# A change to a kernel

A Trainium2 kernel in raw Bass. Each change is traced through the code before it is run; then its result is given, and at the end why.

## The inputs

From the reference program:

~~~python
D_MODEL = 1024
BATCH = 1
SEQ = 1024
DEPTH = 1
CHUNK = 64
D_MIX = D_MODEL
D_CONV = D_MIX // 2
CONV_GROUPS = 8
CONV_WIDTH = 31
HEAD_DIM = 64
N_HEADS = (D_MIX - D_CONV) // HEAD_DIM
N_KV = 2
GROUP = N_HEADS // N_KV
WINDOW = 128
WINDOW_CHUNKS = WINDOW // CHUNK
IN_COLS = 2 * D_CONV + N_HEADS * HEAD_DIM + 2 * N_KV * HEAD_DIM
N_EXPERTS = 32
TOP_K = 4
D_FF = D_MODEL
SWIGLU_LIMIT = 7.0
SWIGLU_ALPHA = 1.702
EXPERT_BLOCK = 128
EPS = 1e-5
kernel_name = "hybrid_conformer_swa_sink_moe_block"
_drawn_inputs = setup_inputs
def setup_inputs(seed: int = 0) -> dict:
    key = jax.random.key(seed)
    ks = jax.random.split(key, 20)
    f32 = jnp.float32
    nrm = lambda k, shape, s: jax.random.normal(k, shape, f32) * s
    return {
        "x": nrm(ks[0], (BATCH, SEQ, D_MODEL), 1.0),
        "norm1_g": 1.0 + nrm(ks[1], (D_MODEL,), 0.02),
        "w_in": nrm(ks[2], (D_MODEL, IN_COLS), D_MODEL ** -0.5),
        "conv_w": nrm(ks[3], (CONV_WIDTH, D_CONV), CONV_WIDTH ** -0.5),
        "conv_b": nrm(ks[4], (D_CONV,), 0.02),
        "conv_ln_g": 1.0 + nrm(ks[5], (D_CONV,), 0.02),
        "conv_ln_b": nrm(ks[6], (D_CONV,), 0.02),
        "q_norm_g": 1.0 + nrm(ks[7], (HEAD_DIM,), 0.02),
        "k_norm_g": 1.0 + nrm(ks[8], (HEAD_DIM,), 0.02),
        "sinks": nrm(ks[9], (N_HEADS,), 1.0),
        "w_out": nrm(ks[10], (D_MIX, D_MODEL), D_MIX ** -0.5),
        "norm2_g": 1.0 + nrm(ks[11], (D_MODEL,), 0.02),
        "router_w": nrm(ks[12], (D_MODEL, N_EXPERTS), D_MODEL ** -0.5),
        "router_b": nrm(ks[13], (N_EXPERTS,), 0.01),
        "w1": nrm(ks[14], (N_EXPERTS, D_MODEL, 2 * D_FF), D_MODEL ** -0.5),
        "b1": nrm(ks[15], (N_EXPERTS, 2 * D_FF), 0.02),
        "w2": nrm(ks[16], (N_EXPERTS, D_FF, D_MODEL), D_FF ** -0.5),
        "b2": nrm(ks[17], (N_EXPERTS, D_MODEL), 0.02),
    }
def setup_inputs(seed=0):
    import zlib
    import numpy as np
    out = dict(_drawn_inputs(seed))
    spreads = {}
    factors = {'q_norm_g': 6.055, 'k_norm_g': 3.577, 'sinks': 4.121, 'b1': 5.498, 'b2': 6.289}
    for name, (base, spread) in spreads.items():
        noise = np.random.default_rng([zlib.crc32(name.encode()), seed]).standard_normal(out[name].shape)
        drawn = base * np.exp(spread * noise) if base else spread * noise
        out[name] = __import__('jax').numpy.asarray(drawn.astype(out[name].dtype))
    for name, factor in factors.items():
        out[name] = (out[name] * factor).astype(out[name].dtype)
    return out
~~~

## The kernel

This version passes the check below. Parts that the changes do not touch are left out, as marked.

~~~python
from contextlib import ExitStack
import numpy as np
import concourse.bass as bass
from concourse import mybir
P = 128
SEQ, D = 1024, 1024
NT = SEQ // P
KD = D // P
D_CONV, WIDTH = 512, 31
CT = D_CONV // P
PAD = WIDTH - 1
HD, NH, NKV = 64, 8, 2
GROUP = NH // NKV
QKV = NH * HD + 2 * NKV * HD
CHUNK = 64
WIN = 3 * CHUNK
NE, TOPK, FF = 32, 4, 1024
MT = FF // P
SLOTS = 256
WIDTHS = [128, 136, 144, 152, 176, 192, 256]
TQ = 64
QMAX = NE + SEQ * TOPK // SLOTS
ROW = D + NE
LIMIT, ALPHA, EPS = 7.0, 1.702, 1e-5
NEG = -1.0e30
HALF = 512
BANK_PAIRS = ((0, 2), (1, 3))
def hybrid_block(nc, x, norm1_g, w_in, conv_w, conv_b, conv_ln_g, conv_ln_b, q_norm_g, k_norm_g, sinks,
                 w_out, norm2_g, router_w, router_b, w1, b1, w2, b2, out):
    f32, bf16, i32, u32 = mybir.dt.float32, mybir.dt.bfloat16, mybir.dt.int32, mybir.dt.uint32
    ALU, ACT, AX = mybir.AluOpType, mybir.ActivationFunctionType, mybir.AxisListType
    ds = bass.ds
    x2 = x.rearrange("b s d -> (b s) d")
    out2 = out.rearrange("b s d -> (b s) d")
    rows_d = nc.dram_tensor("token_rows", [SEQ, ROW], f32, kind="Internal").ap()
    with ExitStack() as ctx:
        ctx.enter_context(nc.allow_non_contiguous_dma(reason="small constants"))
        def sb(name, shape, dt=f32):
            return ctx.enter_context(nc.sbuf_tensor(name, shape, dt))
        def sem(name):
            return ctx.enter_context(nc.semaphore(name))
        KW = 256
        arena = sb("arena", [P, 184 * KW + 192])
        def part(kib, *shape):
            at = int(kib * KW)
            n = int(np.prod(shape))
            flat = arena[:, at:at + n]
            if len(shape) == 1:
                return flat
            if len(shape) == 2:
                return flat.rearrange("p (a b) -> p a b", a=shape[0])
            return flat.rearrange("p (a b c) -> p a b c", a=shape[0], b=shape[1])
        w1_sb = part(0, KD, 2 * FF)
        w2_sb = part(64, MT, D)
        xT = part(96, KD, SLOTS)
        act = part(104, MT, SLOTS)
        yT = part(112, KD, SLOTS)
        g1 = part(120, 2, SLOTS)
        sg = part(122, 2, SLOTS)
        l1 = part(124, 2, SLOTS)
        tt = part(126, 2, SLOTS)
        gath = part(128, 2, ROW)
        ytok = part(144.5, 2, D)
        zeros = part(140, D)[0:2, :]
        onehot = part(152.5, 1024).bitcast(bf16).rearrange("p (t s) -> p t s", t=NT)
        qs = part(0, QKV - NKV * HD)
        sq = part(2.5, QKV - NKV * HD)
        qn = part(5, GROUP + 1, NKV, HD)
        qT = part(7.5, GROUP, P)
        S = part(9.5, NH, WIN)
        prob = part(15.5, NH, SLOTS)
        PTc = part(23.5, NH, P)
        PTp = part(27.5, NH, CHUNK)
# ... lines 74 to 100 left out
        tri_b = sb("tri_b", [P, P], bf16)
        iota_s = sb("iota_s", [P, SLOTS], bf16)
        iota_e = sb("iota_e", [P, NE])
        tokcode = sb("tokcode", [P, NT, 2], bf16)
        tokid = sb("tokid", [P, NT])
        qcol = sb("qcol", [P, 1])
# ... lines 107 to 148 left out
        r8 = sb("r8", [P, NT])
        idf = sb("idf", [P, 4])
        idx_next = sb("idx_next", [P, 2], i32)
        first_rows = sb("first_rows", [2, 2], i32)
# ... lines 153 to 158 left out
        def col(c):
            return cols[:, c:c + 1]
        bank = [ctx.enter_context(nc.psum_tensor(f"bank{b}", [P, HALF], f32)) for b in range(8)]
        x_in = [sem(f"x_in{t}") for t in range(NT)]
# ... lines 163 to 196 left out
        y_mm, yT_ev, yt_mm, yt_ev = sem("y_mm"), sem("yT_ev"), sem("yt_mm"), sem("yt_ev")
        added = [sem(f"added{i}") for i in range(2)]
        pool_past = sem("pool_past")
        dve_own, act_own, pool_own, dve_loop = sem("dve_own"), sem("act_own"), sem("pool_own"), sem("dve_loop")
        N_ROWS, N_SMALL = 10, 4
        ATTN = range(NT)
        EARLY, UNITS = 2, 2 * CT
        def unit_of(s):
            return EARLY + s if EARLY + s < UNITS else None
        block = ctx.enter_context(nc.Block())
        def store_rows(sp, t):
            sp.wait_ge(h_ready, t + 1)
            sp.dma_start(out2[t * P:(t + 1) * P, :], hb[:, t % 4, :]).then_inc(h_out[t % 4], 16)
            sp.wait_ge(gate_ready, t + 1)
            if t == NT - 1:
                sp.wait_ge(v_ready, 1)
            sp.dma_start(rows_d[t * P:(t + 1) * P, :], vrow[:, t % 2, :]).then_inc(row_out[t % 2], 16)
        def expert(w, e):
            return w[e] if isinstance(e, int) else w[ds(e, 1), :, :].rearrange("e a b -> (e a) b")
        def load_w1(sp, c, e):
            src = expert(w1, e)
            for side in range(2):
                lo = side * FF + c * HALF
                sp.dma_start(w1_sb[:, :, lo:lo + HALF],
                             src[:, lo:lo + HALF].rearrange("(k p) n -> p k n", p=P)).then_inc(w1_in[c], 16)
        def load_w2(sp, c, e):
            src = expert(w2, e)
            sp.dma_start(w2_sb[:, :, c * HALF:(c + 1) * HALF],
                         src[:, c * HALF:(c + 1) * HALF].rearrange("(k p) n -> p k n", p=P)).then_inc(w2_in[c], 16)
        def load_b2(sp, e):
            src = b2[e:e + 1, :] if isinstance(e, int) else b2[ds(e, 1), :]
            sp.dma_start(b2_rows, src.to_broadcast([P, D])).then_inc(b2_in, 16)
        @block.sync
        def _(sp):
            def rows(v, n):
                return v.rearrange("(r c) -> r c", r=n)
            as_rows = [(rows30[0:8, :], rows(norm1_g, 8)), (rows30[8:16, :], rows(norm2_g, 8)),
                       (rows30[16:20, :], rows(conv_b, 4)), (rows30[20:24, :], rows(conv_ln_g, 4)),
# ... lines 235 to 290 left out
        def mixed_bank(t):
            return 6 if t == 0 else 2 * (t % 2)
        def older_bank(s):
            return 5 if s == NT - 1 else 2
        def o_bank(s):
            return 4 if s == NT - 1 else 3
        def gather(pool, n):
            pool.wait_ge(idx_ready, n)
            pool.sem_inc(pool_past, 1)
            for h in range(2):
                pool.indirect_dma_start(out=gath[:, h, :], out_offset=None, in_=rows_d,
                                        in_offset=bass.IndirectOffsetOnAxis(ap=idx_next[:, h:h + 1], axis=0)
                                        ).then_inc(gath_in[h], 16)
        def add_rows(pool, h, rows):
            n = rows.shape[0]
            pool.indirect_dma_start(out=out2, out_offset=bass.IndirectOffsetOnAxis(ap=idx_cur[0:n, h:h + 1], axis=0),
                                    in_=rows, in_offset=None, compute_op=ALU.add).then_inc(added[h], 16)
        @block.gpsimd
        def _(pool):
            own = [0]
            def link(ins):
                own[0] += 1
                ins.then_inc(pool_own, 1)
                pool.wait_ge(pool_own, own[0])
            def rsqrt_mean(dst, src, n, done):
                w = src.shape[-1]
                link(pool.tensor_scalar(src, src, 1.0 / n, EPS, ALU.mult, ALU.add))
                pool.tensor_tensor(dst, src, mhalf[:, 0:w], ALU.pow).then_inc(done, 1)
# ... lines 319 to 333 left out
            link(pool.memset(prob, 0.0))
            for dst, pattern, cm in ((iota_s[:], [[1, SLOTS]], 0), (iota_e[:], [[1, NE]], 0),
                                     (tokcode[:, :, 0], [[1, NT]], 0), (tokcode[:, :, 1], [[0, NT]], 1),
                                     (tokid[:], [[P, NT]], 1), (qcol[:], [[0, 1]], 1),
                                     (iota_c[:], [[1, P]], 0), (given[:], [[SLOTS, P // NE], [0, NE]], 0)):
                link(pool.iota(dst, pattern=pattern, base=0, channel_multiplier=cm,
                               allow_small_or_imprecise_dtypes=True))
# ... lines 341 to 344 left out
            def glu(i):
                pool.wait_ge(glu_ev, 2 * (i + 1))
                c, h = divmod(i, 2)
                pool.tensor_tensor(zT[:, c, PAD + h * HALF:PAD + (h + 1) * HALF], sigb[:, i % 2, :],
                                   valb[:, i % 2, :], ALU.mult).then_inc(z_ready, 1)
            def qk_rsqrt(s):
                pool.wait_ge(hss, s + 1)
                if s >= 1:
                    pool.wait_ge(qn_ready, s)
                rsqrt_mean(rs[:, 1, 0:10], ss[:, 1, 0:10], HD, hrs)
# ... lines 355 to 360 left out
                if s + 1 < NT:
                    qk_rsqrt(s + 1)
                if unit_of(s) is not None:
                    glu(unit_of(s))
            for h in range(2):
                pool.wait_ge(lvar, h + 1)
                pool.tensor_tensor(lnr[:, h, :], lnv[:, h, :], mhalf[:, 0:NT // 2], ALU.pow).then_inc(lrs, 1)
            for t in range(NT):
                pool.wait_ge(h_sq, t + 1)
                rsqrt_mean(rs[:, 2, t:t + 1], ss[:, 2, t:t + 1], D, h_rs)
            for i in range(2):
                pool.wait_ge(row_out[i], 16 * (NT // 2))
            gather(pool, 1)
            for i in range(4):
                pool.wait_ge(h_out[i], 16 * (NT // 4))
            link(pool.memset(zeros, 0.0))
            for i in range(2):
                pool.indirect_dma_start(out=out2, out_offset=bass.IndirectOffsetOnAxis(ap=first_rows[:, i:i + 1], axis=0),
                                        in_=zeros, in_offset=None, compute_op=ALU.add).then_inc(added[i], 16)
            pool.wait_ge(tab_ready, 1)
            n_pass = pool.value_load(tabI[0:1, 3 * TQ:3 * TQ + 1], min_val=NE, max_val=QMAX)
            with pool.Fori(0, n_pass) as q:
                over = pool.value_load(tabI[0:1, ds(q + TQ, 1)])
                pool.wait_ge(cur_ready, q + 1)
                pool.wait_ge(xt_mm, q * 4 + 4)
                gather(pool, q + 2)
                pool.wait_ge(y_ready, q + 1)
                for i in range(2):
                    pool.wait_ge(added[i], q * 16 + 16)
                pool.sem_inc(pool_past, 1)
                add_rows(pool, 0, ytok[:, 0, :])
                with pool.If(over < 1):
                    add_rows(pool, 1, zeros)
                with pool.Else():
                    add_rows(pool, 1, ytok[:, 1, :])
            for i in range(2):
                pool.wait_ge(added[i], n_pass * 16 + 16)
        def act_pass(a, q, over):
            q8 = a.snap(q * 8)
            q2 = a.snap(q * 2)
            for m in range(MT):
                a.wait_ge(g1_ready, q8 + m + 1)
                a.wait_ge(sg_free, q8 + m + 1)
                a.activation(sg[:, m % 2, :], g1[:, m % 2, :], ACT.Sigmoid, scale=ALPHA).then_inc(sg_ready, 1)
            def take_yT(d):
                a.wait_ge(y_mm, q8 + d + 1)
                a.activation(yT[:, d, :], bank[2 + d % 2][:, 0:SLOTS], ACT.Copy).then_inc(yT_ev, 1)
            def take_y(b):
                a.wait_ge(yt_mm, q2 + b + 1)
                if b == 0:
                    a.wait_ge(cur_ready, q + 1)
                    for i in range(2):
                        a.wait_ge(added[i], q * 16 + 16)
                lo = b * HALF
                a.activation(ytok[:, 0, lo:lo + HALF], bank[4 + b][:], ACT.Copy, scale=gate_cur[:, 0:1])
                a.activation(ytok[:, 1, lo:lo + HALF], bank[7][:], ACT.Copy, scale=gate_cur[:, 1:2]
                             ).then_inc(yt_ev, 1)
            def take_rows(b):
                a.wait_ge(yt_mm, q2 + b + 1)
                a.sem_inc(y_mm, KD // 2)
                if b == 0:
                    a.wait_ge(cur_ready, q + 1)
                    for i in range(2):
                        a.wait_ge(added[i], q * 16 + 16)
                a.activation(ytok[:, 0, b * HALF:(b + 1) * HALF], bank[4 + b][:], ACT.Copy,
                             scale=gate_cur[:, 0:1]).then_inc(yt_ev, 1)
                a.sem_inc(yT_ev, KD // 2)
# ... lines 428 to 438 left out
        def _(a):
            own = [0]
            def link(ins):
                own[0] += 1
                ins.then_inc(act_own, 1)
                a.wait_ge(act_own, own[0])
            def rows(v, n):
                return v.rearrange("(r c) -> r c", r=n)
            small = [(rows_b1, b1.rearrange("e (m c) -> (e m) c", c=P).rearrange("(g r) c -> r g c", r=P)),
                     (rw[:], router_w.rearrange("(k p) e -> p k e", p=P)),
# ... lines 449 to 451 left out
            def square_x(t):
                a.wait_ge(x_in[t], 16)
                if t >= 1:
                    a.wait_ge(xss, t)
                a.activation(sqx, xin[:, t, :], ACT.Square, accum_out=ss[:, 0, t:t + 1]).then_inc(xss, 1)
            def take_uT(g):
                h, k = divmod(g, KD)
                a.wait_ge(ut_mm, g + 1)
                a.activation(uT[:, k, h * HALF:(h + 1) * HALF], bank[6][:], ACT.Copy, scale=col(G1 + k)
                             ).then_inc(ut_act, 1)
# ... lines 462 to 472 left out
            def take_gate(i, src):
                if i >= 2:
                    a.wait_ge(z_ready, i - 1)
                a.activation(sigb[:, i % 2, :], src[:], ACT.Sigmoid).then_inc(glu_ev, 1)
            def take_val(i, src):
                a.activation(valb[:, i % 2, :], src[:], ACT.Copy).then_inc(glu_ev, 1)
            def tap_zero(i):
                c, h = divmod(i, 2)
                a.wait_ge(z_ready, i + 1)
                a.activation(cT[:, c, h * HALF:(h + 1) * HALF], zT[:, c, h * HALF:(h + 1) * HALF], ACT.Identity,
                             scale=col(CW + c * WIDTH), bias=col(CB + c)).then_inc(first_tap, 1)
# ... lines 484 to 488 left out
            def take_q(s):
                a.wait_ge(q_mm, s + 1)
                a.activation(qs[:, 0:HALF], bank[4][:], ACT.Copy)
                a.activation(sq[:, 0:HALF], bank[4][:], ACT.Square).then_inc(q_ev, 1)
            def take_kv(s):
                a.wait_ge(kv_mm, s + 1)
                if s >= 1:
                    a.wait_ge(qn_ready, s)
                a.activation(qs[:, HALF:HALF + P], bank[5][:, 0:P], ACT.Copy)
                a.activation(sq[:, HALF:HALF + P], bank[5][:, 0:P], ACT.Square)
                a.activation(vv[:, s, :], bank[5][:, P:2 * P], ACT.Copy).then_inc(kv_ev, 1)
            def take_qT(s):
                a.wait_ge(qt_mm, s + 1)
                a.activation(qT, bank[6][:].rearrange("p (j q) -> p j q", j=GROUP), ACT.Copy, scale=col(QG))
                a.activation(kT[:, CHUNK + s * P:CHUNK + (s + 1) * P], bank[7][:, 0:P], ACT.Copy, scale=col(KG)
                             ).then_inc(qt_ev, 1)
# ... lines 505 to 517 left out
            def exps(s):
                a.wait_ge(m_ready, s + 1)
                if s >= 1:
                    a.wait_ge(pt_mm, 3 * s)
                for h in range(NH):
                    a.activation(prob[:, h, CHUNK:], S[:, h, :], ACT.Exp, bias=nmx[:, h:h + 1],
                                 accum_out=den[:, h:h + 1])
                a.activation(es[:], sd[:], ACT.Exp).then_inc(e_ready, 1)
            def normalize(s):
                a.wait_ge(e_ready, s + 1)
                a.wait_ge(rden_ready, s + 1)
                for h in range(NH):
                    p_ = prob[:, h, CHUNK:]
                    last = a.activation(p_, p_, ACT.Copy, scale=rden[:, h:h + 1])
                last.then_inc(p_ready, 1)
            def take_PT(s):
                for g in range(NKV):
                    a.wait_ge(pt_mm, 3 * s + g + 1)
                    a.activation(PTc[:, g * GROUP:(g + 1) * GROUP, :],
                                 bank[g][:].rearrange("p (j q) -> p j q", j=GROUP), ACT.Copy).then_inc(pt_ev, 1)
                a.wait_ge(pt_mm, 3 * s + 3)
                a.activation(PTp, bank[older_bank(s)][:].rearrange("p (j q) -> p j q", j=NH), ACT.Copy
                             ).then_inc(pt_ev, 1)
            def take_o(s):
                a.wait_ge(o_mm, s + 1)
                a.activation(aT[:, :, s * P:(s + 1) * P], bank[o_bank(s)][:].rearrange("p (j q) -> p j q", j=GROUP), ACT.Copy
                             ).then_inc(o_ev, 1)
            def squares(h):
                if h == 1:
                    a.wait_ge(var_mm, 1)
                for c in range(CT):
                    a.wait_ge(cen_done, CT * h + c + 1)
                    a.activation(sqT[:, c, :], cT[:, c, h * HALF:(h + 1) * HALF], ACT.Square).then_inc(csq_done, 1)
            def swish(h):
                for c in range(CT):
                    a.wait_ge(cn_done, CT * h + c + 1)
                    src = cT[:, c, h * HALF:(h + 1) * HALF]
                    a.activation(src, src, ACT.Silu, bias=col(LB + c), scale=col(LG + c)).then_inc(mix_ready, 1)
# ... lines 556 to 590 left out
            def h_square(t):
                a.wait_ge(h_ready, t + 1)
                if t >= 1:
                    a.wait_ge(h_sq, t)
                a.activation(hsq, hb[:, t % 4, :], ACT.Square, accum_out=ss[:, 2, t:t + 1]
                             ).then_inc(h_sq, 1)
            def take_vT(t):
                if t >= 1:
                    a.wait_ge(lt_mm, t)
                for b in range(2):
                    a.wait_ge(vt_mm, 2 * t + b + 1)
                    a.activation(vT[:, 4 * b:4 * b + 4, :], bank[4 + b][:].rearrange("p (k q) -> p k q", k=4),
                                 ACT.Copy).then_inc(vt_ev, 1)
            def take_lT(t):
                a.wait_ge(lt_mm, t + 1)
                a.activation(lgT[:], bank[6][:, 0:P], ACT.Copy).then_inc(lt_ev, 1)
            def gate_exp(t):
                a.wait_ge(lg_neg, t + 1)
                a.activation(eg[:], lg[:], ACT.Exp, bias=gs[:, 0:1]).then_inc(eg_ready, 1)
# ... lines 610 to 634 left out
            for i in range(4):
                a.wait_ge(xt_mm, i + 1)
                for k in (2 * i, 2 * i + 1):
                    last = a.activation(xT[:, k, :], bank[6 + i % 2][:, (k % 2) * SLOTS:(k % 2 + 1) * SLOTS], ACT.Copy,
                                        scale=col(G2 + k))
                last.then_inc(xt_ev, 1)
# ... lines 641 to 646 left out
        OWN = 32
        def dve_pass(v, q, e, e_next, prep, one_hots, take_idx, take_xT):
# ... lines 649 to 651 left out
            def link(ins):
                own[0] += 1
                ins.then_inc(dve_loop, 1)
                v.wait_ge(dve_loop, q32 + own[0])
            link(v.tensor_copy(b1c[:], b1T[:, ds(e * (2 * MT), 2 * MT)]))
            def hidden_a(m):
                r = m % 2
                if m >= 2:
                    v.wait_ge(act_ready, q8 + (m - 1))
                v.wait_ge(hid_mm, q8 + m + 1)
                v.tensor_scalar(g1[:, r, :], bank[r][:, 0:SLOTS], b1c[:, m:m + 1], LIMIT, ALU.add, ALU.min
                                ).then_inc(g1_ready, 1)
                v.tensor_scalar(l1[:, r, :], bank[r][:, SLOTS:], b1c[:, MT + m:MT + m + 1], LIMIT + 1.0,
                                ALU.add, ALU.min).then_inc(hid_free, 1)
            def hidden_b(m):
                r = m % 2
                v.wait_ge(sg_ready, q8 + m + 1)
                own[0] += 1
                v.tensor_tensor(tt[:, r, :], g1[:, r, :], sg[:, r, :], ALU.mult).then_inc(dve_loop, 1)
                v.wait_ge(dve_loop, q32 + own[0])
                v.sem_inc(sg_free, 1)
                v.scalar_tensor_tensor(act[:, m, :], l1[:, r, :], 1.0 - LIMIT, tt[:, r, :], ALU.max, ALU.mult
                                       ).then_inc(act_ready, 1)
            hidden_a(0)
            for m in range(1, MT):
# ... lines 677 to 684 left out
                if m == 3:
                    for i in range(2):
                        v.wait_ge(added[i], q * 16 + 16)
                    for h in range(2):
                        v.wait_ge(gath_in[h], q * 16 + 16)
# ... lines 690 to 713 left out
        def _(v):
            own = [0]
            def link(ins):
                own[0] += 1
                ins.then_inc(dve_own, 1)
                v.wait_ge(dve_own, own[0])
# ... lines 720 to 722 left out
            def norm_x(t):
                v.wait_ge(xrs, t + 1)
                v.tensor_scalar(xin[:, t, :], xin[:, t, :], rs[:, 0, t:t + 1], None, ALU.mult).then_inc(u_ready, 1)
            def take_uT(g):
                h, k = divmod(g, KD)
                v.wait_ge(ut_mm, g + 1)
                v.tensor_scalar(uT[:, k, h * HALF:(h + 1) * HALF], bank[7][:], col(G1 + k), None, ALU.mult
                                ).then_inc(ut_dve, 1)
# ... lines 731 to 743 left out
            link(v.tensor_reduce(tc[:, 0:1], lg[:], AX.X, ALU.add))
            link(v.tensor_scalar(tc[:, 1:2], qcol[:], tc[:, 0:1], float(SLOTS // NE), ALU.subtract, ALU.mult))
            v.wait_ge(small_in, 16 * N_SMALL)
            for k in range(KD):
# ... lines 748 to 752 left out
            SPLIT = 16
# ... lines 754 to 759 left out
            def tap(c, lo, hi, j):
                v.wait_ge(first_tap, 2 * c + hi)
                lo, n = lo * HALF, (hi - lo) * HALF
                out_ = cT[:, c, lo:lo + n]
                link(v.scalar_tensor_tensor(out_, zT[:, c, lo + j:lo + j + n], col(CW + c * WIDTH + j), out_,
                                            ALU.mult, ALU.add))
                if c == CT - 1 and j == WIDTH - 1:
                    v.sem_inc(conv_done, 1)
            def some_taps(n, blocks):
                halves = 0
                while taps and halves < 2 * n and 2 * taps[0][0] + taps[0][2] <= blocks:
                    halves += taps[0][2] - taps[0][1]
                    tap(*taps.pop(0))
            def norm_qk(s, blocks):
# ... lines 774 to 786 left out
            def softmax_a(s):
                v.wait_ge(s_ev, 4 * s + 4)
                link(v.tensor_reduce(mx[:], S, AX.X, ALU.max))
                link(v.tensor_tensor(mx[:], mx[:], sink[:], ALU.max))
                v.tensor_scalar_mul(nmx[:], mx[:], -1.0)
                v.tensor_tensor(sd[:], sink[:], mx[:], ALU.subtract).then_inc(m_ready, 1)
            def softmax_b(s):
                v.wait_ge(e_ready, s + 1)
                link(v.tensor_tensor(den[:], den[:], es[:], ALU.add))
                v.reciprocal(rden[:], den[:]).then_inc(rden_ready, 1)
            def center(h):
                v.wait_ge(mean_mm, h + 1)
                for c in range(CT):
                    t_ = cT[:, c, h * HALF:(h + 1) * HALF]
                    v.tensor_tensor(t_, t_, bank[5][:], ALU.subtract).then_inc(cen_done, 1)
            def deviation(h):
                v.wait_ge(var_mm, h + 1)
                v.tensor_scalar_add(lnv[:, h, :], bank[4][:, 0:NT // 2], EPS).then_inc(lvar, 1)
            def rescale(h):
                v.wait_ge(ln_mm, h + 1)
                v.wait_ge(cen_done, CT * (h + 1))
                for c in range(CT):
                    t_ = cT[:, c, h * HALF:(h + 1) * HALF]
                    v.tensor_tensor(t_, t_, bank[4][:], ALU.mult).then_inc(cn_done, 1)
# ... lines 811 to 838 left out
            def residual(t):
                v.wait_ge(xh_in[t % 2], 16 * (t // 2 + 1))
                if t >= 4:
                    v.wait_ge(h_out[t % 4], 16 * (t // 4))
                for b in range(2):
                    v.wait_ge(wo_mm, 2 * t + b + 1)
                    v.tensor_tensor(hb[:, t % 4, b * HALF:(b + 1) * HALF], bank[mixed_bank(t) + b][:],
                                    xh[:, t % 2, b * HALF:(b + 1) * HALF], ALU.add).then_inc(h_ready if b else h_half, 1)
            def norm_v(t):
                v.wait_ge(h_rs, t + 1)
                if t >= 2:
                    v.wait_ge(row_out[t % 2], 16 * (t // 2))
                v.tensor_scalar(vrow[:, t % 2, 0:D], hb[:, t % 4, :], rs[:, 2, t:t + 1], None, ALU.mult)
# ... lines 852 to 866 left out
                link(v.tensor_tensor(gg[:], eg[:], Mf[:, t, :], ALU.mult))
                link(v.tensor_reduce(gs[:, 1:2], gg[:], AX.X, ALU.add))
                link(v.reciprocal(gs[:, 2:3], gs[:, 1:2]))
                v.tensor_scalar(vrow[:, t % 2, D:ROW], gg[:], gs[:, 2:3], None, ALU.mult).then_inc(gate_ready, 1)
            for t in range(NT + 1):
                if t < NT:
                    residual(t)
                    if t == 0:
                        deviation(1)
                        softmax_b(NT - 1)
                        rescale(1)
                    if t < NT - 1:
                        norm_v(t)
                if 1 <= t <= NT:
                    route(t - 1)
            v.wait_ge(rank_mm, 1)
            pos_mm = bank[0][:, 0:NT * NE].rearrange("p (t e) -> p t e", e=NE)
            link(v.tensor_copy(nE[:], bank[0][:, NT * NE:NT * NE + NE]))
            link(v.scalar_tensor_tensor(rka[:, :, 0], tokid[:], nE[:, 0:1], pos_mm[:, :, 0], ALU.add, ALU.subtract))
            link(v.tensor_tensor(rkd[:, :, 0], pos_mm[:, :, 0], rka[:, :, 0], ALU.subtract))
            link(v.tensor_tensor(rkd[:, :, 0], rkd[:, :, 0], Mf[:, :, 0], ALU.mult))
            link(v.tensor_tensor(r8[:], rka[:, :, 0], rkd[:, :, 0], ALU.add))
            def prep(ranks, base):
                return v.tensor_scalar(r8[:], ranks, base, None, ALU.subtract)
            def one_hots():
                for t in range(NT):
                    last = v.tensor_scalar(onehot[:, t, :], iota_s[:], r8[:, t:t + 1], None, ALU.is_equal)
                last.then_inc(oh_ready, 1)
            one_hots()
            v.tensor_copy(pos[:], pos_mm)
            def take_idx():
                halves = idf[:].rearrange("p (h c) -> p c h", c=2)
                return v.tensor_copy(idf[:], bank[6][:, 0:4]), lambda: v.scalar_tensor_tensor(
                    idx_next[:], halves[:, 0], float(P), halves[:, 1], ALU.mult, ALU.add)
            v.wait_ge(idx_mm, 1)
            first, second = take_idx()
            link(first)
            second().then_inc(idx_ready, 1)
            ROUNDS = P // NE
            left, tier, circ, keys, hits = (cand[:, i, :] for i in range(5))
            EXPERT, BASE, OWN_KEY, OWN_CIRC, AT, RUN, WRAP, TIER, PACK = range(9)
            def t1(c):
                return tc[:, c:c + 1]
            link(v.tensor_tensor(left.rearrange("p (j e) -> p j e", j=ROUNDS), nE[:].unsqueeze(1).to_broadcast([P, ROUNDS, NE]),
                                 given[:].rearrange("p (j e) -> p j e", j=ROUNDS), ALU.subtract))
            link(v.tensor_scalar(tier, left, float(WIDTHS[0]), None, ALU.is_gt))
            for n in WIDTHS[1:-1]:
                link(v.scalar_tensor_tensor(tier, left, float(n), tier, ALU.is_gt, ALU.add))
            link(v.tensor_tensor(hits, left, least[:], ALU.is_le))
            link(v.scalar_tensor_tensor(tier, hits, float(TQ), tier, ALU.mult, ALU.add))
            v.tensor_reduce(dead[:], hits, AX.X, ALU.add)
            link(v.tensor_scalar(circ, tier, tier[:, 0:1], None, ALU.subtract))
            link(v.tensor_scalar(keys, circ, 0.0, float(len(WIDTHS)), ALU.is_lt, ALU.mult))
            v.tensor_reduce(wraps[:], keys, AX.X, ALU.max)
            link(v.tensor_tensor(circ, circ, keys, ALU.add))
            link(v.scalar_tensor_tensor(keys, circ, float(P), iota_c[:], ALU.mult, ALU.add))
            link(v.tensor_tensor(hits, keys, ident[:], ALU.mult))
            link(v.tensor_reduce(t1(OWN_KEY), hits, AX.X, ALU.add))
            v.tensor_scalar(t1(OWN_CIRC), t1(OWN_KEY), qcol[:], 1.0 / P, ALU.subtract, ALU.mult)
            link(v.tensor_scalar(hits, keys, t1(OWN_KEY), None, ALU.is_lt))
            link(v.tensor_reduce(t1(AT), hits, AX.X, ALU.add))
            link(v.tensor_scalar(hits, circ, t1(OWN_CIRC), None, ALU.is_equal))
            v.tensor_reduce(t1(RUN), hits, AX.X, ALU.add)
            link(v.tensor_tensor(t1(WRAP), t1(OWN_CIRC), tier[:, 0:1], ALU.add))
            link(v.scalar_tensor_tensor(t1(PACK), t1(WRAP), float(P), t1(RUN), ALU.mult, ALU.add))
# ... lines 932 to 942 left out
            def take_xT(before, i):
                v.wait_ge(xt_mm, before + i + 1)
                for k in (2 * i, 2 * i + 1):
                    last = v.tensor_scalar(xT[:, k, :], bank[6][:, (k % 2) * SLOTS:(k % 2 + 1) * SLOTS],
                                           col(G2 + k), None, ALU.mult)
                last.then_inc(xt_ev, 1)
            v.sem_inc(hid_free, 2)
            v.sem_inc(sg_free, 2)
            link(v.tensor_tensor(rka[:], tokid[:].unsqueeze(2).to_broadcast([P, NT, NE]), pos[:], ALU.subtract))
            link(v.tensor_tensor(rka[:], rka[:], nE[:].unsqueeze(1).to_broadcast([P, NT, NE]), ALU.add))
            link(v.tensor_tensor(rkd[:], pos[:], rka[:], ALU.subtract))
            link(v.tensor_tensor(rkd[:], rkd[:], Mf[:], ALU.mult))
            link(v.tensor_tensor(rank[:], rka[:], rkd[:], ALU.add))
            for i in range(4):
                v.wait_ge(h_out[i], 16 * (NT // 4))
            v.wait_ge(tab_ready, 1)
            n_pass = v.value_load(tabI[0:1, 3 * TQ:3 * TQ + 1], min_val=NE, max_val=QMAX)
            with v.Fori(0, n_pass) as q:
                e = v.value_load(tabI[0:1, ds(q, 1)])
                e_next = v.value_load(tabI[0:1, ds(q + 1, 1)])
                dve_pass(v, q, e, e_next, prep, one_hots, take_idx, take_xT)
        def pe_pass(pe, q, n, halves, slots_to_tokens, trans_x):
            mm = pe.matmul
            q2, q4, q8 = pe.snap(q * 2), pe.snap(q * 4 + 4), pe.snap(q * 8)
            q16, q32 = pe.snap(q * 16 + 16), pe.snap(q * 32 + 32)
            for m in range(MT):
                if m % 4 == 0:
                    pe.wait_ge(w1_in[m // 4], q32)
                pe.wait_ge(hid_free, q8 + m + 1)
                for side in range(2):
                    lo = side * FF + m * P
                    for k in range(KD):
                        if m == 0 and side == 0 and k % 2 == 0:
                            pe.wait_ge(xt_ev, q4 - 3 + k // 2)
                        last = mm(bank[m % 2][:, side * SLOTS:side * SLOTS + n],
                                  w1_sb[:, k, lo:lo + P], xT[:, k, 0:n],
                                  start=k == 0, stop=k == KD - 1)
                last.then_inc(hid_mm, 1)
                if m == 3:
                    slots_to_tokens(q + 2)
            def down(d, ms):
                if 0 in ms:
                    if d % 4 == 0:
                        pe.wait_ge(w2_in[d // 4], q16)
                    pe.wait_ge(yT_ev, q8 + d + 1)
                for m in ms:
                    if d == 0 or (d == 1 and m == MT - 1):
                        pe.wait_ge(act_ready, q8 + m + 1)
                    last = mm(bank[2 + d % 2][:, 0:n],
                              w2_sb[:, m, d * P:(d + 1) * P], act[:, m, 0:n],
                              start=m == 0, stop=m == MT - 1)
                if MT - 1 in ms:
                    last.then_inc(y_mm, 1)
            def trans_y(d):
                pe.wait_ge(yT_ev, q8 + d + 3)
                if d == 0:
                    pe.wait_ge(yt_ev, q2)
                if d == 4:
                    pe.wait_ge(yt_ev, q2 + 1)
                c = (d % 4) * P
                pe.transpose(bank[4 + d // 4][:, c:c + P], yT[:, d, 0:P], ident[:])
                last = pe.transpose(bank[7][:, c:c + P], yT[:, d, P:], ident[:])
                if d % 4 == 3:
                    last.then_inc(yt_mm, 1)
            def down_rows(b, ms):
                if 0 in ms:
                    pe.wait_ge(w2_in[b], q16)
                    pe.wait_ge(yt_ev, q2)
                for m in ms:
                    if b == 0:
                        pe.wait_ge(act_ready, q8 + m + 1)
                    last = mm(bank[4 + b][:], act[:, m, 0:P], w2_sb[:, m, b * HALF:(b + 1) * HALF],
                              start=m == 0, stop=m == MT - 1)
                if MT - 1 in ms:
                    last.then_inc(yt_mm, 1)
            if n == P:
# ... lines 1019 to 1021 left out
                pe.wait_ge(idx_ready, q + 2)
                trans_x(q4, 0, halves)
                down_rows(0, range(4, 7))
                trans_x(q4, 1, halves)
                down_rows(0, [7])
                down_rows(1, range(2))
                trans_x(q4, 2, halves)
                down_rows(1, range(2, 4))
                trans_x(q4, 3, halves)
                down_rows(1, range(4, MT))
                return
            down(0, range(MT - 1))
            down(1, range(MT - 1))
# ... lines 1035 to 1056 left out
        def _(pe):
            mm = pe.matmul
            pe.wait_ge(ident_ready, 1)
            pe.wait_ge(rows_in, 16 * N_ROWS)
# ... lines 1061 to 1065 left out
            def trans_u(h):
                pe.wait_ge(u_ready, 4 * (h + 1))
                for g in range(h * KD, (h + 1) * KD):
                    if g >= 2:
                        pe.wait_ge(ut_act if g % 2 == 0 else ut_dve, g // 2)
                    for t in range(4):
                        last = pe.transpose(bank[6 + g % 2][:, t * P:(t + 1) * P],
                                            xin[:, 4 * h + t, (g % KD) * P:(g % KD + 1) * P], ident[:])
                    last.then_inc(ut_mm, 1)
            def gated(i, side, dst):
                c, h = divmod(i, 2)
                lo = side * D_CONV + c * P
                for k in range(KD):
                    last = mm(dst[:], w_cv[:, k, lo:lo + P], uT[:, k, h * HALF:(h + 1) * HALF],
                              start=k == 0, stop=k == KD - 1)
                return last
            for i in range(EARLY):
                trans_u(i)
# ... lines 1084 to 1095 left out
            def gate_unit(s):
                pe.wait_ge(glu_ev, 2 * unit_of(s))
                if s >= 1:
                    pe.wait_ge(s_ev, 4 * (s - 1) + 2)
                gated(unit_of(s), 1, bank[2]).then_inc(gate_mm, 1)
            def val_unit(s):
                pe.wait_ge(qt_ev, s + 1)
                gated(unit_of(s), 0, bank[7]).then_inc(val_mm, 1)
            def proj_q(s):
                if s == 0:
                    pe.wait_ge(wqkv_in, 16)
                    pe.wait_ge(cols_done, 1)
                else:
                    pe.wait_ge(q_ev, s)
                for k in range(KD):
                    last = mm(bank[4][:], uT[:, k, s * P:(s + 1) * P], w_qkv[:, k, 0:HALF], start=k == 0,
                              stop=k == KD - 1)
                last.then_inc(q_mm, 1)
            def proj_kv(s):
                if s == 0:
                    pe.wait_ge(wqkv_in, 16)
                    pe.wait_ge(b1_done, 1)
                else:
                    pe.wait_ge(kv_ev, s)
                for k in range(KD):
                    last = mm(bank[5][:, 0:2 * P], uT[:, k, s * P:(s + 1) * P], w_qkv[:, k, HALF:QKV], start=k == 0,
                              stop=k == KD - 1)
                last.then_inc(kv_mm, 1)
            def trans_q(s):
                pe.wait_ge(qn_ready, s + 1)
                if s >= 1:
                    pe.wait_ge(qt_ev, s)
                flat = qn.rearrange("p j g d -> p j (g d)")
                for j in range(GROUP):
                    pe.transpose(bank[6][:, j * P:(j + 1) * P], flat[:, j, :], ident[:])
                if s >= 1 and unit_of(s - 1) is not None:
                    pe.wait_ge(glu_ev, 2 * unit_of(s - 1) + 2)
                pe.transpose(bank[7][:, 0:P], flat[:, GROUP, :], ident[:]).then_inc(qt_mm, 1)
            def scores(s):
# ... lines 1135 to 1137 left out
                for pair in BANK_PAIRS:
# ... lines 1139 to 1143 left out
                    for i in range(2):
                        for b in pair:
                            g, j = divmod(2 * b + i, GROUP)
                            last = mm(bank[b][:, i * WIN:(i + 1) * WIN], qT[g * HD:(g + 1) * HD, j, :],
                                      kT[g * HD:(g + 1) * HD, s * P:s * P + WIN], start=True, stop=True)
                            if i == 1:
# ... lines 1150 to 1164 left out
            def weigh_v(s):
                pe.wait_ge(pt_ev, 3 * s + 3)
                for g in range(NKV):
                    o = bank[o_bank(s)][g * HD:(g + 1) * HD, :]
                    last = mm(o, vv[:, s, g * HD:(g + 1) * HD], PTc[:, g * GROUP:(g + 1) * GROUP, :],
                              start=True, stop=s == 0)
                    if s >= 1:
                        last = mm(o.rearrange("p (j q) -> p j q", j=GROUP)[:, :, 0:CHUNK],
                                  vv[:, s - 1, g * HD:(g + 1) * HD], PTp[:, g * GROUP:(g + 1) * GROUP, :],
                                  start=False, stop=True)
                last.then_inc(o_mm, 1)
            def out_half(t, part_, sides=(0, 1), ins=range(CT)):
# ... lines 1177 to 1189 left out
                for b in sides:
                    for i in ins:
                        src = (aT if part_ == 0 else cT)[:, i, t * P:(t + 1) * P]
                        k = i + (CT if part_ == 0 else 0)
                        last = mm(bank[mixed_bank(t) + b][:], src, w_o[:, k, b * HALF:(b + 1) * HALF],
                                  start=part_ == 0 and i == 0, stop=part_ == 1 and i == CT - 1)
                    if part_ == 1:
                        last.then_inc(wo_mm, 1)
            def mean_sum(h, lo, hi):
                if lo == 0:
                    pe.wait_ge(kv_ev, NT)
                    pe.wait_ge(consts, 1)
                    if h == 1:
                        pe.wait_ge(cen_done, CT)
                pe.wait_ge(conv_done, 2 if h == 1 and hi == CT else 1)
                for c in range(lo, hi):
                    last = mm(bank[5][:], ones_ln[:], cT[:, c, h * HALF:(h + 1) * HALF], start=c == 0, stop=c == CT - 1)
                if hi == CT:
                    last.then_inc(mean_mm, 1)
            def var_sum(h, t):
                if t == 0:
                    if h == 0:
                        pe.wait_ge(q_ev, NT)
                    else:
                        pe.wait_ge(cn_done, CT)
                    pe.wait_ge(csq_done, CT * (h + 1))
                for c in range(CT):
                    last = mm(bank[4][:, t:t + 1], sqT[:, c, t * P:(t + 1) * P], ones_ln[:, 0:1], start=c == 0,
                              stop=c == CT - 1)
                if t == NT // 2 - 1:
                    last.then_inc(var_mm, 1)
            def spread(h):
                pe.wait_ge(lrs, h + 1)
                for t in range(NT // 2):
                    last = pe.transpose(bank[4][:, t * P:(t + 1) * P], lnr[:, h, t:t + 1].to_broadcast([P, P]), ident[:])
                last.then_inc(ln_mm, 1)
# ... lines 1226 to 1258 left out
            def keep_busy(n):
                for _ in range(n):
                    mm(bank[3][:, 0:SLOTS], ident[:], b1T[:, 0:SLOTS], start=True, stop=True)
            def fold_logits(u):
                pe.wait_ge(lt_ev, u + 1)
                mm(bank[6][:, P:P + NE], lgT[:], fold[:], start=True, stop=True).then_inc(lg_mm, 1)
            for t in range(NT + 1):
                if t < NT:
# ... lines 1267 to 1298 left out
                    spread(1)
                    out_half(1, 0, (1,), range(2, CT))
                if t == NT:
                    keep_busy(1)
                if 1 <= t <= NT:
                    u = t - 1
                    pe.wait_ge(vt_ev, 2 * u + 2)
                    if u >= 1:
                        pe.wait_ge(lg_neg, u)
                    for j in range(2):
                        for g in range(4):
                            last = mm(bank[6][g * NE:(g + 1) * NE, 0:P], rw[:, 4 * j + g, :], vT[:, 4 * j + g, :],
                                      start=j == 0, stop=j == 1)
                    last.then_inc(lt_mm, 1)
                if t == 1:
                    trans_p(NT - 1)
                    weigh_v(NT - 1)
            keep_busy(1)
            fold_logits(NT - 1)
            def rank_terms(t, us):
                for u in us:
                    pe.wait_ge(mask_ready, u + 1)
                    last = mm(bank[0][:, t * NE:(t + 1) * NE], tri_b[:] if u == t else ones_b[:], Mb[:, u, :],
                              start=u == 0, stop=u == min(t, NT - 1))
                return last
            pe.wait_ge(h_ready, NT)
            for t in range(NT - 1):
                rank_terms(t, range(t + 1))
            keep_busy(4)
            rank_terms(NT, range(NT))
            rank_terms(NT - 1, range(NT)).then_inc(rank_mm, 1)
            keep_busy(6)
            def slots_to_tokens(n):
                pe.wait_ge(oh_ready, n)
                for h in range(2):
                    for t in range(NT):
                        last = mm(bank[6][:, 2 * h:2 * h + 2], onehot[:, t, h * P:(h + 1) * P], tokcode[:, t, :],
                                  start=t == 0, stop=t == NT - 1)
                last.then_inc(idx_mm, 1)
            def trans_x(before, i, halves=2):
                if i >= 1:
                    pe.wait_ge(xt_ev, before + i)
                for k in (2 * i, 2 * i + 1):
                    for h in range(halves):
                        last = pe.transpose(bank[6][:, (k % 2) * SLOTS + h * P:(k % 2) * SLOTS + (h + 1) * P],
                                            gath[:, h, k * P:(k + 1) * P], ident[:])
                last.then_inc(xt_mm, 1)
            slots_to_tokens(1)
            keep_busy(11)
            def first_x(i, h):
                if i >= 2 and h == 0:
                    pe.wait_ge(xt_ev, i - 1)
                for k in (2 * i, 2 * i + 1):
                    last = pe.transpose(bank[6 + i % 2][:, (k % 2) * SLOTS + h * P:(k % 2) * SLOTS + (h + 1) * P],
                                        gath[:, h, k * P:(k + 1) * P], ident[:])
                if h == 1:
                    last.then_inc(xt_mm, 1)
            for h in range(2):
                pe.wait_ge(gath_in[h], 16)
                for i in range(2):
                    first_x(i, h)
                if h == 0:
                    keep_busy(3)
                    pe.wait_ge(diag_ready, 1)
                    mm(bank[1][:, 0:4 * TQ], ones_f[:], diag[:], start=True, stop=True).then_inc(tab_mm, 1)
            for h in range(2):
                first_x(2, h)
            pe.wait_ge(tab_ready, 1)
            n_laps = pe.value_load(tabI[0:1, 3 * TQ + 1:3 * TQ + 2], min_val=1, max_val=2)
# ... lines 1368 to 1371 left out
            with pe.Fori(0, n_laps) as lap:
                lap_base = pe.snap(lap * (len(WIDTHS) * P))
                def passes(begin, end, n, halves):
                    with pe.Fori(begin, end):
                        q = pe.snap(done, min_val=0, max_val=QMAX - 1)
                        pe_pass(pe, q, n, halves, slots_to_tokens, trans_x)
                        pe.reg_add(done, done, 1)
                for i, n in enumerate(WIDTHS):
# ... lines 1380 to 1390 left out
_INS = ["x", "norm1_g", "w_in", "conv_w", "conv_b", "conv_ln_g", "conv_ln_b", "q_norm_g", "k_norm_g", "sinks",
        "w_out", "norm2_g", "router_w", "router_b", "w1", "b1", "w2", "b2"]
def kernel(**inputs):
# ... lines 1394 to 1397 left out
    for name in _INS:
        a = np.ascontiguousarray(inputs[name])
        arrays[f"in_{name}"] = a
        args.append(nc.dram_tensor(f"in_{name}", a.shape, mybir.dt.from_np(a.dtype), kind="ExternalInput").ap())
    out = nc.dram_tensor("out", (1, SEQ, D), mybir.dt.float32, kind="ExternalOutput").ap()
    hybrid_block(nc, *args, out)
    r = run_bass_kernel_spmd(nc, [arrays], core_ids=[0])
    return r.results[0]["out"]
~~~

## The check

Each version is built for the chip and then run in the instruction-level simulator with its race detector on. The run must end, and the outputs must be finite and agree with the reference within bounds. A version can fail by a data race, a semaphore race, a deadlock, NaN or inf, wrong values, a read of memory that it has not written, or a refusal by the build. The simulator fills memory that was never written with NaN and refuses most reads of bytes that still belong to an earlier tile. The race detector takes semaphore waits and drains, with what follows from them, as order. Queue order serves between TensorE's matmuls and transposes, except in the row-tile case below; on another engine it does not order a compute instruction's write after an earlier compute instruction's read, whatever the distance. It also counts as data races, when nothing orders them, two engines on one PSUM bank and 32-partition quadrant, reads included; two matmuls from different row tiles of one tiling mode into one bank and quadrant; and two Pool instructions in which different Q7 cores both read or both write the same 16 partitions, the cores being counted from each operand's start partition. A wait on an engine's compute instruction covers its earlier compute instructions. Most reads of SBUF or PSUM bytes last written under another tensor's name are refused, padding included.

## Change 1, to the kernel above

~~~diff
--- before.py
+++ after.py
@@ -896,7 +896,7 @@
             v.tensor_copy(pos[:], pos_mm)
             def take_idx():
                 halves = idf[:].rearrange("p (h c) -> p c h", c=2)
-                return v.tensor_copy(idf[:], bank[6][:, 0:4]), lambda: v.scalar_tensor_tensor(
+                return v.tensor_copy(idf[:], bank[2][:, SLOTS:SLOTS + 4]), lambda: v.scalar_tensor_tensor(
                     idx_next[:], halves[:, 0], float(P), halves[:, 1], ALU.mult, ALU.add)
             v.wait_ge(idx_mm, 1)
             first, second = take_idx()
@@ -979,7 +979,7 @@
                                   start=k == 0, stop=k == KD - 1)
                 last.then_inc(hid_mm, 1)
                 if m == 3:
-                    slots_to_tokens(q + 2)
+                    slots_to_tokens(q + 2, halves)
             def down(d, ms):
                 if 0 in ms:
                     if d % 4 == 0:
@@ -1328,11 +1328,11 @@
             rank_terms(NT, range(NT))
             rank_terms(NT - 1, range(NT)).then_inc(rank_mm, 1)
             keep_busy(6)
-            def slots_to_tokens(n):
+            def slots_to_tokens(n, halves=2):
                 pe.wait_ge(oh_ready, n)
-                for h in range(2):
+                for h in range(halves):
                     for t in range(NT):
-                        last = mm(bank[6][:, 2 * h:2 * h + 2], onehot[:, t, h * P:(h + 1) * P], tokcode[:, t, :],
+                        last = mm(bank[2][:, SLOTS + 2 * h:SLOTS + 2 * h + 2], onehot[:, t, h * P:(h + 1) * P], tokcode[:, t, :],
                                   start=t == 0, stop=t == NT - 1)
                 last.then_inc(idx_mm, 1)
             def trans_x(before, i, halves=2):
~~~

### Trace

1. Hunks in order.
   - `take_idx` reads `bank[2][:, 256:260]` instead of `bank[6][:, 0:4]`.
   - `pe_pass` passes `halves` to `slots_to_tokens`.
   - `slots_to_tokens` loops over `range(halves)`, default 2, and writes bank 2 columns 256+2h to 257+2h. Semaphores `oh_ready`, `idx_mm` and `idx_ready` keep their counts.

2. Operands. Bank 2 is [128, 512] fp32, so columns 256..259 fit. The matmul has M=128, N=2, and its operands are unchanged. VectorE reads one PSUM tensor into `idf`, as before. `last` exists for halves 1 or 2, so `idx_mm` still rises once per call.

3. First call, `slots_to_tokens(1)`, halves=2. Who used bank 2 before? `mixed_bank(7)` is 2, read by `residual(7)` on VectorE. PE has waited `h_ready` for NT before the rank sums, and that increment follows the b=0 read as well. After the call PE runs `keep_busy(11)` in bank 3, then `first_x` in banks 6 and 7, and the table matmul in bank 1. None touches bank 2 while VectorE copies it. The first `down(0)` lies behind `gath_in`, hence behind `gather(pool, 1)`, which waited on `idx_ready`.

4. Written bits. Does `start=t == 0` for h=1 spoil h=0? The first group is closed after t=7. Clearing bits leaves data alone, as the Trainium skill's PSUM page says, so columns 256..257 keep their sums. The call sits at m==3 of the hidden loop, before the printed `down(0, ...)`, so no printed group is open in bank 2. `down` writes `0:n`, n at most 256, never columns 256..259.

5. Previous pass's readers. In a wide pass `take_yT(6)` on ScalarE reads bank 2. `trans_y(6)` waits `yT_ev >= q8+9`; with a head start of 2 implied by `down`'s `q8+d+1`, that is the seventh copy, d=6. PE passes it before the next pass, so the new write at m==3 is ordered. In narrow passes `take_rows` reads banks 4 and 5 only.

6. VectorE's read against PE's next write to bank 2. Narrow branch: `pe.wait_ge(idx_ready, q + 2)` precedes `trans_x`, and the next bank 2 write is one pass later. That is closed. Wide branch: `down(0, range(MT - 1))` follows the hidden loop directly, waiting only `w2_in`, `yT_ev` and `act_ready` from q8+1. The old `idx_ready` wait protected bank 6, not this write. What remains is `hid_free >= q8+8` at m=7, covering VectorE through `hidden_a(5)`. If the copy is issued before `hidden_a(5)`, it is covered; after it, there is a race. Its place in `dve_pass` is not printed, so this step stays open.

7. halves=1, where do columns 258..259 come from? They hold the last two-half result, first from `slots_to_tokens(1)`. They are written under the same tensor, finite, and give tokens 0..1023. `idx_next[:, 1]` is stale but in range, and the second gather fetches real rows. `trans_x(q4, i, halves)` with halves=1 ignores `gath[:, 1]`, so in the transposes no value follows from it. `halves` describes the next pass, as its use in `trans_x` shows, so a coming wide pass still gets both halves.

8. Scatter with the stale index. For `over < 1`, `add_rows(pool, 1, zeros)` takes n=2: rows 0 and 1 of `idx_cur[:, 1]`. Previously `rank` placed all tokens in distinct slots for one expert, so the two scatters named disjoint rows. Now the two stale tokens may be among the 128 of `add_rows(pool, 0, ...)`. Both adds are in flight with no wait between them. The Trainium skill's DMA page warns that an accumulate landing between another's read and write loses it, so on the chip a sum could be lost. In the simulator the addend is zero, so sums stay right if each add is applied whole. Both DMAs name all of `out2` already in the passing code, so a coarse view by the detector is ruled out; a row-precise view would report it. Which one holds is unseen.

9. Counts. `idx_mm`, `idx_ready`, `gath_in` and `added` each advance once per pass as before, so there is no new deadlock. Values for wide passes are unchanged.

10. Weighing. No printed line proves a failure. The riskiest access is the wide `down(0)` into bank 2 after the VectorE copy, expected to be closed by `hid_free` at m=7 if the copy stands early in the loop. Second is the overlap of the zero scatter. Either would be a data race. The forecast is a narrow pass.

Verdict before the run: it passes the check (chance of passing: 54 in 100).

### Result

The version failed with a data race.

~~~text
RaceCondition: Single-core race (core 0)
READ(out) without proper synchronization with prior op WRITE(out) that updates added0 to 48, but this READ only waited on added0 >= 32. Both are SDMA packets (numbered per (queue, engine) ring, over the whole run, in the order their producers registered them): prior is packet #10 on SWDGE queue 0 (qPoolDynamic) engine 0; current is packet #11 on SWDGE queue 0 (qPoolDynamic) engine 6: different SDMA engines of one queue, and nothing but a waited semaphore orders packets across engines. Remedy: wait the earlier DMA's semaphore before issuing the later one, or keep every packet of one destination [cut]
Prior Instruction I-460 :  PL DMACopy out=[dt.float32@out_set:[[1024, 1024], [1, 1024]]] in=[dt.float32@arena_set+36992:[[47296, 128], [1, 1024]], dt.int32@idx_cur_set:[[2, 128], [1, 1]], R[Pool_last_index_458]] queue=qPoolDynamic mode=Copy oob_is_err=True cce_op=AluOpType.add single_packet=False ant_dge_precooked=False  update:S[added0]+=16
Current Instruction I-465 :  PL DMACopy out=[dt.float32@out_set:[[1024, 1024], [1, 1024]]] in=[dt.float32@arena_set+35840:[[47296, 2], [1, 1024]], dt.int32@idx_cur_set+1:[[2, 2], [1, 1]], R[Pool_last_index_463]] queue=qPoolDynamic mode=Copy oob_is_err=True cce_op=AluOpType.add single_packet=False ant_dge_precooked=False  update:S[added1]+=16
~~~

## Trying a fix

Step 8 found this: I-460 is `add_rows(pool, 0, ytok[:, 0, :])` and I-465 is `add_rows(pool, 1, zeros)`, its two rows taken from the stale `idx_cur[:, 1]`. I-460 raises `added0` to 48; I-465 follows only 32. Being cut, the remedy stops midway. Step 6's open `down(0)` is guarded too.

~~~diff
--- before.py
+++ after.py
@@ -391,4 +391,5 @@
                 add_rows(pool, 0, ytok[:, 0, :])
                 with pool.If(over < 1):
+                    pool.wait_ge(added[0], q * 16 + 32)
                     add_rows(pool, 1, zeros)
                 with pool.Else():
@@ -1031,4 +1032,5 @@
                 down_rows(1, range(4, MT))
                 return
+            pe.wait_ge(idx_ready, q + 2)
             down(0, range(MT - 1))
             down(1, range(MT - 1))
~~~

In pass q the first scatter raises `added[0]` to 16q+32, so the zero scatter now starts after it has landed, while the narrow `slots_to_tokens` and bank 2 stay. Wide scatters use fresh, disjoint halves. The `idx_ready` wait orders the VectorE copy before `down(0)`. What it needs of PE, `idx_mm` included, is already issued, so a deadlock is unlikely. A left-out reader of the stale second half, or the new wait inside a branch, is the remaining risk. Chance of passing: 83 in 100.

The patched version passed the check.

The run confirms that the wait for `q * 16 + 32` on `added[0]` removes the reported race; the patched version was not run on a chip. That wait cures the fault and gives up the overlap of the two adds in a narrow pass. The `idx_ready` wait, and the forecast's deadlock argument for it, rest on the left-out part of `dve_pass`, so the wait may be order beyond need.

## Why change 1 failed

The deciding rule stands in the message and on the Trainium skill's DMA page: only a waited semaphore orders packets on different engines, and an accumulate reads its row and writes it later. Before the change both index halves came from one ranking, so the two adds named disjoint rows. On a chip the zero add could write back the old row and lose the expert's contribution.

The trace in hindsight. Step 8 found the right pair and then left it undecided. It said that a coarse view "is ruled out; a row-precise view would report it", and then "Which one holds is unseen", although its own elimination had left only the row-precise view. With 1024 × 4 / 32 = 128 tokens per expert on average, many passes should be narrow, so overlap in some pass was to be expected. The zero addend was no comfort, because an accumulate rewrites the row.

Step 7's "no value follows from it" holds for the transposes of `gath[:, 1]`, but that step followed the stale column only into the gather.

Step 10 ranked the bank 2 hazard first and called it "expected to be closed", although step 6 had left it open. The patched version adds a wait on `idx_ready` there, so its pass does not show whether the hazard was real. The zero scatter in it still names stale rows of `out`, but after the first add has landed.

To carry over. When a change stops refreshing part of an index buffer, follow every indirect DMA that still uses it, padding adds of zero included, and check that accumulates in flight together still name disjoint rows, or put a semaphore wait between them.
